# A change to a kernel

A Trainium2 kernel in raw Bass. Each change is traced through the code before it is run; then its result is given, and at the end why.

## The inputs

From the reference program:

~~~python
D_MODEL = 1024
BATCH = 1
SEQ = 256
DEPTH = 2
N_MIXERS = 2
N_POOL_GROUPS = 4
POOL_GROUP = D_MODEL // N_POOL_GROUPS
POOL_WINDOWS = (2, 4, 8, 16)
N_HEADS = 16
QK_NOPE = 64
QK_ROPE = 32
V_HEAD = 64
Q_LORA = D_MODEL // 4
KV_LORA = D_MODEL // 8
ROPE_THETA = 10000.0
D_FF = 11 * D_MODEL // 4
Q_BLOCK = 128
EPS = 1e-6
N_MOD = 9
N_POOL_LAYERS = (DEPTH + 1) // 2
N_MLA_LAYERS = DEPTH // 2
ATTN_SCALE = (QK_NOPE + QK_ROPE) ** -0.5
DEPTH_2 = 1
N_HEADS_A = 8
N_KV_HEADS_A = 2
HEAD_DIM_A = 64
IDX_HEADS = 8
IDX_DIM = 64
TOPK_MAX = 256
CONV_CH = 512
CONV_WIDTH = 31
N_MEM = 256
MEM_HEADS = 4
MEM_HEAD_DIM = 128
N_BRANCHES = 3
N_GROUPS = 4
EXPERTS_PER_GROUP = 8
N_EXPERTS = N_GROUPS * EXPERTS_PER_GROUP
TOP_K_INNER = 2
D_FF_EXPERT = 256
IN_COLS = sum(SPLIT_SIZES)
_drawn_inputs = setup_inputs
def setup_inputs(seed=0):
    out = dict(first_inputs(seed))
    for name, value in second_inputs(seed + 1).items():
        if name != "x":
            out[name + "_2"] = value
    return out
def setup_inputs(seed=0):
    import zlib
    import numpy as np
    out = dict(_drawn_inputs(seed))
    spreads = {}
    factors = {'pool_b': 2.883,
     'mla_q_norm': 4.269,
     'g_mix_2': 3.305,
     'b_gate_2': 8.0,
     'g_qa_2': 8.0,
     'g_ka_2': 8.0,
     'g_idx_k_2': 5.437,
     'conv_b_2': 8.0,
     'ln_g_2': 15.05,
     'ln_b_2': 37.712,
     'g_mem_2': 8.0,
     'g_qm_2': 8.0,
     'g_km_2': 8.0,
     'b_rg_2': 64.0,
     'b_re_2': 58.167,
     'g_ffn_2': 7.681}
    for name, (base, spread) in spreads.items():
        noise = np.random.default_rng([zlib.crc32(name.encode()), seed]).standard_normal(out[name].shape)
        drawn = base * np.exp(spread * noise) if base else spread * noise
        out[name] = __import__('jax').numpy.asarray(drawn.astype(out[name].dtype))
    for name, factor in factors.items():
        out[name] = (out[name] * factor).astype(out[name].dtype)
    return out
~~~

## The kernel

This version passes the check below. Parts that the changes do not touch are left out, as marked.

~~~python
from contextlib import ExitStack
import numpy as np
import concourse.bass as bass
from concourse import mybir
F32 = mybir.dt.float32
F32R = mybir.dt.float32r
I32 = mybir.dt.int32
AF = mybir.ActivationFunctionType
ALU = mybir.AluOpType
AX_X = mybir.AxisListType.X
P = 128
T = 2
S = 256
# ... lines 14 to 19 left out
NUNIT = 6
# ... lines 21 to 30 left out
AB = [4, 5]
# ... lines 32 to 41 left out
class Values:
    def __init__(self):
        self.n, self.of, self.final = 0, {}, False
    def put(self, *name):
        self.n += 1
        if name:
            self.same(*name)
        return 1
    def same(self, *name):
        if self.final:
            assert self.of[name] == self.n, name
        else:
            assert name not in self.of, name
            self.of[name] = self.n
# ... lines 56 to 68 left out
        self.unit_at = self.chunk_at = self.split_at = 0
        self.later, self.rate, self.after = Later(), 1.5, None
        self.holder = {}
    def wait_ge(self, sem, value):
        if value > self.top.get(sem.name, 0):
            self.e.wait_ge(sem, value)
            self.top[sem.name] = value
    def own(self):
        self.wait_ge(self.sem, self.values.n)
    def frees(self, bank, sem, values, *name):
        self.holder[bank] = (sem, values, name)
    def take(self, bank):
        if bank in self.holder:
# ... lines 82 to 87 left out
class Later:
    def __init__(self):
        self.steps, self.left = [], 0.0
    def add(self, step, name=None):
        self.steps.append([step, next(step), name])
    def one(self):
        step, weight, name = self.steps[0]
        weight = next(step, None)
# ... lines 96 to 108 left out
def plan(I):
    chunks, units = [], []
    def rows(key, w, k0, kk, c0, n, conv=True):
        v = w.rearrange("(k p) n -> p k n", p=P)[:, k0:k0 + kk, c0:c0 + n]
        chunks.append((key, [(v, 0)], kk, n, conv))
    def block(key, w, c0, n, K=KD):
# ... lines 115 to 168 left out
    for m, (key, pieces, kk, n, conv) in enumerate(chunks):
# ... lines 170 to 172 left out
def build(nc, I, out_ap):
    ctx = ExitStack()
    with ctx:
# ... lines 176 to 179 left out
        pe_done, act_done, dve_done = sem("pe_done"), sem("act_done"), sem("dve_done")
        tp, ta, tv = Values(), Values(), Values()
        PS = ctx.enter_context(nc.psum_tensor("banks", [P, 8, 512], F32))
        PB = [PS[:, i, :] for i in range(8)]
        raw = [sb(f"raw{i}", [P, CHUNK]) for i in range(NRAW)]
        uh = [sb(f"uh{i}", [P, UNIT], F32R) for i in range(NUNIT)]
        ul = [sb(f"ul{i}", [P, UNIT], F32R) for i in range(NUNIT)]
# ... lines 187 to 198 left out
        full = sb("full", [P, 2, 512])
# ... lines 200 to 203 left out
        st = sb("st", [P, 278])
# ... lines 205 to 259 left out
        lat = xf[:, 0:832].rearrange("p (a b) -> p a b", b=416)
        qr = A(T, 1536)
        kr = A(T, 1536)
        vr = A(T, 1024)
        cqT = xf[:, 1024:1536].rearrange("p (a b) -> p a b", b=S)
        ckT = xf[:, 1536:1792]
# ... lines 266 to 272 stand in the diff
        A = Arena(XN_END)
        QK = A(T, 19, 64)
        V = A(T, 128)
        QM_AT = A.at
        QM = A(T, 4, 128)
# ... lines 278 to 315 left out
        kv_units = [u for u, un in enumerate(units) if chunks[un[0]][0] == ("kv",)]
        k_end, v_end = kv_units[4], kv_units[7] + 1
        unit_of = {}
        for u, (m, h, kk, n) in enumerate(units):
# ... lines 320 to 323 left out
        for m, c in enumerate(chunks):
            fills[m % NRAW] += 16 * len(c[1])
            landed.append(fills[m % NRAW])
        def take_unit(eng, key):
            u = eng.unit_at
            m, h, kk, n = units[u]
            assert chunks[m][0][:len(key)] == key, (chunks[m][0], key)
            assert m == eng.chunk_at, (m, eng.chunk_at, key)
            eng.unit_at += 1
            eng.chunk_at += h
            return u, kk, n
        def take_raw(eng, key):
            m = eng.chunk_at
            k, pieces, kk, n, conv = chunks[m]
            assert k[:len(key)] == key and not conv, (k, key)
            eng.chunk_at += 1
            return m, raw[m % NRAW][:, 0:kk * n].rearrange("p (k n) -> p k n", n=n)
        def stream(sp, lo, hi):
            for m in range(lo, hi):
# ... lines 343 to 347 left out
                key, pieces, kk, n, conv = chunks[m]
# ... lines 349 to 357 left out
        def split_high(act, upto):
            while may_split(act, upto):
                u = act.split_at
                m, h, kk, n = units[u]
                w, r = kk * n, u % NUNIT
                act.wait_ge(ring[m % NRAW], landed[m])
                if u >= NUNIT:
                    act.wait_ge(pe_done, tp("used", u - NUNIT))
                act.e.activation(uh[r][:, 0:w], raw[m % NRAW][:, h * w:(h + 1) * w], AF.Copy).then_inc(
                    act_done, ta.put("hi", u))
                act.split_at += 1
        def split_low(dve, upto):
            while may_split(dve, upto):
                u = dve.split_at
                m, h, kk, n = units[u]
                w, r = kk * n, u % NUNIT
                dve.wait_ge(act_done, ta("hi", u))
                dve.e.tensor_tensor(ul[r][:, 0:w], raw[m % NRAW][:, h * w:(h + 1) * w], uh[r][:, 0:w].bitcast(F32),
                                    ALU.subtract).then_inc(dve_done, tv.put("lo", u))
                dve.split_at += 1
        def units_act(act, key, K, mid=None):
            k = 0
            while k < K:
                split_high(act, act.unit_at + NUNIT - 1)
                u, kk, n = take_unit(act, key)
# ... lines 383 to 385 left out
                split_high(act, u + NUNIT - 1)
# ... lines 387 to 389 left out
            split_high(act, act.unit_at + NUNIT - 2)
        def held_act(act, key, held, ahead=0):
# ... lines 392 to 395 left out
        def held_dve(dve, key, held, ahead=0):
# ... lines 397 to 400 left out
        def units_dve(dve, key, K, mid=None):
# ... lines 402 to 431 left out
        def linear(pe, key, K, lhi, llo, ready, banks, first=True, last=True, mid=None, tiles=T, done=None):
# ... lines 433 to 446 left out
        def linear_by_tile(pe, key, held, k0, K, lhi, llo, ready, banks, begin=True, mid=None, done=None,
                           mid_at=None):
# ... lines 449 to 470 left out
        def keep_busy(pe, b, n):
            pe.take(b)
            pe.wait_ge(loaded("ident"), 16)
            pe.wait_ge(loaded("sum4"), 16)
            for _ in range(n):
                pe.e.matmul(PB[b][:, 0:P], ident[:, :], sum4[:, :], start=True, stop=True)
# ... lines 477 to 504 left out
        def ada_copy_act(act, a, b, buf):
            act.wait_ge(pe_done, tp("ada_p", a))
            act.own()
            act.e.activation(buf, PB[b], AF.Copy).then_inc(act_done, ta.put("ada_c", a))
# ... lines 509 to 591 left out
        def rstd_dve(dve, q, dst, ss, n, weight=1.0, o=0):
            c, w = ss.shape[-1], weight * n ** 0.5
            r, a = st[:, 160 + o:160 + o + c], st[:, 192:192 + c]
            dve.own()
            dve.wait_ge(act_done, ta("root", q))
            dve.e.reciprocal(r, r).then_inc(dve_done, tv.put())
            dve.own()
            dve.e.scalar_tensor_tensor(a, ss, n * EPS, r, ALU.add, ALU.mult).then_inc(dve_done, tv.put())
            dve.own()
            dve.e.scalar_tensor_tensor(a, a, -0.5 * w, r, ALU.mult, ALU.mult).then_inc(dve_done, tv.put())
            dve.own()
            dve.e.scalar_tensor_tensor(dst, a, 1.5 * w, r, ALU.add, ALU.mult).then_inc(dve_done, tv.put("rstd", q))
        def rstd_act(act, q, ss, n, o=0):
            act.wait_ge(dve_done, tv("eps"))
            act.own()
            act.e.activation(st[:, 160 + o:160 + o + ss.shape[-1]], ss, AF.Sqrt, bias=eps_col(n)).then_inc(
                act_done, ta.put("root", q))
        def squares_act(act, dst, src, *name, junk=full[:, :, :].rearrange("p a b -> p (a b)")):
            act.own()
            act.e.activation(junk, src, AF.Square, accum_out=dst).then_inc(act_done, ta.put(*name))
# ... lines 612 to 623 left out
        def turn_pe(pe, q, K, src, ready, bk=(4, 5, 6, 7), diag=False, last=("tl",), by=None):
# ... lines 625 to 641 left out
        def full_parts(g):
            return full[:, g % 2, :].rearrange("p (k n) -> p k n", n=S)
        def plain_act(act, q, K, dst, bk=(4, 5, 6, 7)):
            for g in range(K // 2):
                act.wait_ge(pe_done, tp("T", q, g))
                act.e.activation(dst[:, 2 * g:2 * g + 2, :], bank_parts(bk[g % 4]), AF.Copy).then_inc(
# ... lines 648 to 654 left out
        def scaled_act(act, q, K, dst):
            for g in range(K // 2):
                act.wait_ge(dve_done, tv("tf", q, g))
                act.e.activation(dst[:, 2 * g:2 * g + 2, :], full_parts(g), AF.Copy).then_inc(
                    act_done, ta.put("th", q, g))
                split_high(act, act.unit_at + g + 1)
# ... lines 661 to 664 left out
        def scaled_dve(dve, q, K, dst_h, dst_l, scale, bias, bk=(4, 5, 6, 7)):
            for g in range(K // 2):
                dve.wait_ge(pe_done, tp("T", q, g))
                dve.own()
                for k in range(2):
                    tf = dve.e.tensor_scalar(full_parts(g)[:, k, :], bank_parts(bk[g % 4])[:, k, :], scale(2 * g + k),
                                             bias(2 * g + k), ALU.mult, ALU.add)
                    tf.then_inc(dve_done, tv.put())
                tv.same("tf", q, g)
                split_low(dve, dve.unit_at + g)
# ... lines 675 to 694 left out
        def pre_dve(dve, s):
            dve.later.flush()
            if s:
# ... lines 698 to 700 left out
                split_low(dve, dve.unit_at)
# ... lines 702 to 711 left out
        def post_dve(dve, s, weight, *name):
# ... lines 713 to 718 left out
            update_dve(dve, s, weight)
        def update_dve(dve, s, weight):
            rstd_dve(dve, ("post", s), st[:, 6:8], st[:, 4:6], D, weight)
# ... lines 722 to 725 left out
        def modulated(q):
            return lambda k: ab[:, q, 0, k:k + 1], lambda k: ab[:, q, 1, k:k + 1]
# ... lines 728 to 737 left out
        def edge_part(t, g):
            return full[:, g // 2, (g % 2) * 256:(g % 2) * 256 + 256].rearrange("p (k n) -> p k n", n=P)
# ... lines 740 to 751 left out
        def edge_ready(pe, q):
            return lambda k, t: pe.wait_ge(dve_done, tv("tl", q, t, k // 2))
        def edge_pe(pe, s, q, key, banks, done):
            keep_busy(pe, EDGE_BANKS[3], 16)
# ... lines 756 to 762 stand in the diff
                    act_done, ta.put("th", q, t, g))
            def x_root(t):
                rstd_act(act, ("diag", q, t), st[:, 104 + t:105 + t], D, o=2 + t)
            act.wait_ge(loaded("sum4"), 16)
            act.e.activation(st[:, 258:259], sum4[:, 0:1], AF.Sqrt).then_inc(act_done, ta.put())
            for t in range(T):
                act.wait_ge(pe_done, tp("y", s, t))
                squares_act(act, st[:, 100 + t:101 + t], ypsum2(t), "sq", s, t, junk=y_junk)
                rstd_act(act, ("post", s, t), st[:, 100 + t:101 + t], D, o=t)
            act.wait_ge(dve_done, tv("x", s, 0))
            squares_act(act, st[:, 104:105], x[:, 0, :], junk=xn[:, 0, :])
            x_root(0)
            high(0, 0)
            high(0, 1)
            act.wait_ge(dve_done, tv("x", s, 1))
            squares_act(act, st[:, 105:106], x[:, 1, :], junk=xn[:, 1, :])
            x_root(1)
            for t in range(T):
                for g in range(2 - 2 * t, 4):
                    high(t, g)
# ... lines 783 to 790 stand in the diff
                dve.own()
                for k in (2 * g, 2 * g + 1):
                    dve.e.tensor_scalar(edge_part(t, g)[:, k % 2, :], PB[b][:, (k % 2) * P:(k % 2 + 1) * P], scale(k),
                                        bias(k), ALU.mult, ALU.add).then_inc(dve_done, tv.put())
                tv.same("tf", q, t, g)
# ... lines 796 to 803 left out
            def x_rstd(t):
                rstd_dve(dve, ("diag", q, t), st[:, 106 + t:107 + t], st[:, 104 + t:105 + t], D, o=2 + t)
# ... lines 806 to 812 left out
            def y_rstd(t):
                rstd_dve(dve, ("post", s, t), st[:, 102 + t:103 + t], st[:, 100 + t:101 + t], D, weight, o=t)
# ... lines 815 to 833 left out
            scaled(1, 2)
            low(1, 1)
            scaled(1, 3)
# ... lines 837 to 843 stand in the diff
            def spread(b):
                pe.wait_ge(dve_done, tv("ug", q, b, 1))
                pe.take(6)
# ... lines 847 to 863 left out
            for b in range(nb):
                hb = up_banks(b)
                if b or not begun:
                    linear(pe, up(b), KD, lh, ll, ready, [[hb[0]], [hb[1]]],
# ... lines 868 to 876 left out
        def ffn_act(act, q, nb, up, down, between, tail=None, begun=False, edge=False):
            def spread(b):
# ... lines 879 to 881 left out
                act.e.activation(gT_h[b % 2][:, :, :], PB[6][:, :].rearrange("p (a b) -> p a b", b=S),
                                 AF.Copy).then_inc(act_done, ta.put("gh", q, b))
            for b in range(nb):
# ... lines 885 to 889 left out
                for t in range(T):
                    if b == 0 and begun:
                        act.wait_ge(pe_done, tp("h", q, 0, t))
                    act.e.activation(sg[:, t, :], PB[up_banks(b)[t]][:, 0:256], AF.Silu).then_inc(
                        act_done, ta.put("silu", q, b, t))
# ... lines 895 to 903 left out
        def ffn_dve(dve, q, nb, up, down, between, combine=False, tail=None, begun=False, edge=False):
# ... lines 905 to 910 left out
            for b in range(nb):
# ... lines 912 to 915 left out
                for t in range(T):
                    dve.wait_ge(act_done, ta("silu", q, b, t))
# ... lines 918 to 988 left out
        def start_pe(pe):
            pe.wait_ge(loaded("ident"), 16)
            pe.wait_ge(loaded("c"), 16)
            pe.e.transpose(PB[7][:, 0:8], stk0, ident[0:8, 0:8]).then_inc(pe_done, tp.put("cT"))
# ... lines 993 to 1008 left out
        def start_act(act):
            act.wait_ge(pe_done, tp("cT"))
# ... lines 1011 to 1065 left out
        def kv_pe(pe):
            ready = parts_ready(pe, "mem")
# ... lines 1068 to 1081 left out
        def kv_act(act):
# ... lines 1083 to 1087 left out
            for t in range(T):
                act.e.activation(KM[:, t, :], PB[4 + t], AF.Copy).then_inc(act_done, ta.put("k", t))
# ... lines 1090 to 1093 left out
            split_high(act, act.unit_at + 1)
            ada_copy_act(act, ADA_POOL[0], POOL_BANKS[0], START_BUFS[0])
            for g in range(4):
                act.wait_ge(pe_done, tp("T", 1, g))
                for k in range(2):
                    kk = 2 * g + k
                    act.e.activation(hp[:, kk, 8:264], bank_parts(g)[:, k, :], AF.Identity, bias=ab[:, 1, 1, kk:kk + 1],
                                     scale=ab[:, 1, 0, kk:kk + 1]).then_inc(act_done, ta.put())
                ta.same("tf", 1, g)
            ada_copy_act(act, ADA_POOL[1], POOL_BANKS[1], START_BUFS[1])
            act.end = v_end + 2
            split_high(act, act.unit_at + 5)
            post_act(act, 1, "pool")
        def v_act(act):
            units_act(act, ("kv",), KD)
            act.wait_ge(pe_done, tp("v"))
            for t in range(T):
                act.e.activation(VM[:, t, :], PB[4 + t], AF.Copy).then_inc(act_done, ta.put("v", t))
            act.end = main_units
        def kv_dve(dve):
# ... lines 1114 to 1124 left out
            split_low(dve, dve.unit_at)
            pool_scale_dve(dve, *pool_w, (2, 3))
            pool_dve(dve)
            for n, a in enumerate(ADA_POOL):
                ada_end_dve(dve, a, POOL_BANKS[n])
            split_low(dve, dve.unit_at + 2)
# ... lines 1131 to 1133 left out
        def pool_pe(pe, m, w):
# ... lines 1135 to 1142 left out
            for g in range(4):
                if g == 1:
                    for n, a in enumerate(ADA_POOL):
# ... lines 1146 to 1153 left out
            tp.same("pool")
# ... lines 1155 to 1162 left out
        def pool_dve(dve):
            for g in range(4):
                src, n = hp[:, 2 * g:2 * g + 2, :], 272
                dve.wait_ge(act_done, ta("tf", 1, g))
                for i in range(g + 1):
# ... lines 1168 to 1171 left out
                    dve.e.tensor_tensor(dst[:, :, 0:n], src[:, :, 0:n], src[:, :, sh:sh + n], ALU.add).then_inc(
                        dve_done, tv.put())
                    src = dst
# ... lines 1175 to 1177 left out
                for c in (0, S - h) if g else (0,):
                    e = src[:, :, o + c:o + c + h]
# ... lines 1180 to 1182 left out
                dve.e.scalar_tensor_tensor(zT[:, 2 * g:2 * g + 2, :], src[:, :, o:o + S], 0.5 / h,
                                           hp[:, 2 * g:2 * g + 2, 8:264], ALU.mult, ALU.subtract).then_inc(
                    dve_done, tv.put("z", g))
        def rope_dve(dve, v, nh, half, cos, sin, tmp):
            x1, x2 = v[:, :, 0:half], v[:, :, half:2 * half]
            c = cos.unsqueeze(1).to_broadcast([P, nh, half])
            s = sin.unsqueeze(1).to_broadcast([P, nh, half])
            a, b = (v_[:, 0:nh * half].rearrange("p (h d) -> p h d", d=half) for v_ in tmp)
            dve.own()
            dve.e.tensor_tensor(a, x2, s, ALU.mult).then_inc(dve_done, tv.put())
            dve.e.tensor_tensor(b, x1, s, ALU.mult).then_inc(dve_done, tv.put())
            dve.own()
            dve.e.tensor_tensor(x1, x1, c, ALU.mult).then_inc(dve_done, tv.put())
            dve.e.tensor_tensor(x2, x2, c, ALU.mult).then_inc(dve_done, tv.put())
            dve.own()
            dve.e.tensor_tensor(x1, x1, a, ALU.subtract).then_inc(dve_done, tv.put())
            dve.e.tensor_tensor(x2, x2, b, ALU.add).then_inc(dve_done, tv.put())
        class Heads:
            def __init__(self, q, nh, hd, vd, q_row, k_row, kshare, v_row, o_row, scale, pr, pT, masked=False):
                self.q, self.nh, self.hd, self.vd = q, nh, hd, vd
                self.q_row, self.k_row, self.kshare, self.v_row, self.o_row = q_row, k_row, kshare, v_row, o_row
                self.scale, self.pr, self.pT, self.masked = scale, pr, pT, masked
                self.weight = 2.2 if masked else 1.6
                self.m2 = [st[:, 96:98], st[:, 98:100]]
                self.sums, self.rs = st[:, 64:64 + 2 * nh], st[:, 224:224 + 2 * nh]
# ... lines 1208 to 1214 stand in the diff
                for t in range(T):
                    mm = pe.e.transpose(PB[6][0:hd, S + t * P:S + (t + 1) * P], A.k_row(h // A.kshare, t), ident[:, :])
                mm.then_inc(pe_done, tp.put("qkT", q, h))
                pe.frees(6, act_done, ta, "qk", q, h)
            def one(h):
                i, b = h % 2, AB[h % 2]
                pe.wait_ge(act_done, ta("qk", q, h))
                pe.take(b)
                for t in range(T):
                    mm = pe.e.matmul(PB[b][:, t * S:(t + 1) * S], qk[i][0:hd, t * P:(t + 1) * P], qk[i][0:hd, S:2 * S],
# ... lines 1225 to 1251 left out
            for h in range(A.nh + 3):
                yield A.weight
# ... lines 1254 to 1265 left out
        def heads_act(act, A):
            q, hd = A.q, A.hd
            for h in range(A.nh + 3):
                yield A.weight
                if h < A.nh:
# ... lines 1271 to 1273 left out
                    act.e.activation(qk[h % 2][0:hd, :], PB[6][0:hd, :], AF.Copy).then_inc(act_done, ta.put("qk", q, h))
                if 1 <= h <= A.nh:
# ... lines 1276 to 1280 left out
                    for t in range(T):
                        src = full[:, i, t * S:(t + 1) * S] if A.masked else PB[AB[i]][:, t * S:(t + 1) * S]
                        act.e.activation(A.pr[i][:, t * S:(t + 1) * S], src, AF.Exp, bias=A.m2[i][:, t:t + 1],
                                         scale=A.scale, accum_out=A.sums[:, 2 * k + t:2 * k + t + 1]).then_inc(
                            act_done, ta.put())
                    ta.same("exp", q, k)
                if 2 <= h <= A.nh + 1:
# ... lines 1288 to 1291 left out
                    act.e.activation(A.pT[k % 2], PB[7][:, :], AF.Copy).then_inc(act_done, ta.put("pT", q, k))
            yield 1.2
        def heads_dve(dve, A, extra=None):
            q, vd = A.q, A.vd
            for h in range(A.nh + 3):
                yield A.weight
                if extra is not None:
                    extra()
                if 1 <= h <= A.nh:
# ... lines 1301 to 1311 left out
                    dve.e.tensor_scalar(A.m2[i], A.m2[i], -A.scale, None, ALU.mult).then_inc(
# ... lines 1313 to 1322 left out
                        A.o_row(t)[:, hb * n0:(hb + 1) * n0, :], PB[YB[t][hb]].rearrange("p (h d) -> p h d", d=vd),
                        rv[:, hb * n0:(hb + 1) * n0, t:t + 1].to_broadcast([P, n0, vd]), ALU.mult).then_inc(
                        dve_done, tv.put("o", q, t, hb))
        MLA = Heads("mla", 16, 96, 64, lambda h, t: qrv[:, t, h, :], lambda h, t: krv[:, t, h, :], 1,
# ... lines 1327 to 1344 stand in the diff
                                        ident[:, :])
# ... lines 1346 to 1357 stand in the diff
                                         start=True, stop=True)
                        if (t, c) == (1, 1):
                            mm.then_inc(pe_done, tp.put("raw", m))
                            tp.same("kv", n, t, c)
                        else:
                            mm.then_inc(pe_done, tp.put("kv", n, t, c))
# ... lines 1364 to 1371 stand in the diff
                        m, w = wq[k]
                        pe.wait_ge(ring[m % NRAW], landed[m])
                        mm = pe.e.matmul(PB[b][:, :], cqT[:, k, t * P:(t + 1) * P], w[:, 0, c * 512:(c + 1) * 512],
                                         start=(k == 0), stop=(k == 1))
                    mm.then_inc(pe_done, tp.put("q", t, c))
                    if c == 1:
                        pe.frees(b, dve_done, tv, "q", t, c)
                    else:
# ... lines 1380 to 1386 stand in the diff
            keep_busy(pe, 0, 9)
            linear(pe, ("mo",), KD - 2, lh, ll, parts_ready(pe, "mo"), YB, last=False)
# ... lines 1389 to 1395 stand in the diff
                    act.own()
                    act.e.activation(full[:, t, a:a + n], PB[t][:, a:a + n], AF.Square, scale=n ** -0.5,
                                     accum_out=st[:, 10 + 2 * t + c:11 + 2 * t + c]).then_inc(act_done, ta.put())
# ... lines 1399 to 1441 stand in the diff
            for t in range(T):
                rope_dve(dve, lat[:, t, 384:416].rearrange("p (h d) -> p h d", h=1), 1, 16, ropeC[:, 0, t, :],
                         ropeC[:, 1, t, :], tmp4)
# ... lines 1445 to 1459 stand in the diff
            units_dve(dve, ("mo",), KD - 2)
            held_dve(dve, ("mo",), 2, 4)
        PAIRS = [(1, 3), (0, 2)]
        f64 = lambda a: a.rearrange("p (h d) -> p h d", d=64)
        QA = Heads("qa", 8, 64, 64, lambda h, t: QK[:, t, h, :], lambda h, t: QK[:, t, 8 + h, :], 4,
                   lambda c, h: V[:, c, h * 64:(h + 1) * 64],
                   lambda t: om[:, t, :].rearrange("p (h d) -> p h d", d=64), 0.125, pr6, pT6, masked=True)
        QMEM = Heads("qm", 4, 128, 128, lambda h, t: QM[:, t, h, :], lambda h, t: KMv[:, t, h, :], 1,
# ... lines 1468 to 1479 left out
        NORMS = {"ki": (lambda t: QK[:, t, 10:11, :], 1, 64, [(0, 1, gqk[:, 2:3, :])]),
                 "qa": (lambda t: QK[:, t, 0:10, :], 10, 64, [(0, 8, gqk[:, 0:1, :]), (8, 2, gqk[:, 1:2, :])]),
                 "qm": (lambda t: QM[:, t, :, :], 4, 128, [(0, 4, gqm[:, 0:1, :])]),
                 "km": (lambda t: KMv[:, t, :, :], 4, 128, [(0, 4, gqm[:, 1:2, :])])}
# ... lines 1484 to 1495 left out
        def norm_dve(dve, q, ready):
# ... lines 1497 to 1499 left out
            for t in range(T):
                yield nh * hd * 2.1e-3
                ready()
# ... lines 1503 to 1506 left out
            tv.same("ss", q)
            yield 1.5
            rstd_dve(dve, ("norm", q), rr, ss, hd)
            for t in range(T):
# ... lines 1511 to 1514 left out
                for a, n, g in gains:
# ... lines 1516 to 1518 left out
                    dve.e.tensor_tensor(v(t)[:, a:a + n, :], v(t)[:, a:a + n, :], g.to_broadcast([P, n, hd]),
                                        ALU.mult).then_inc(dve_done, tv.put("normed", q, t, a))
        def rope_steps_dve(dve, key, a, n, ready):
            for t in range(T):
                yield n * 0.22
                dve.wait_ge(loaded("rope32"), 16)
                ready()
                rope_dve(dve, QK[:, t, a:a + n, :], n, 32, rp32[:, 0, t, :], rp32[:, 1, t, :],
                         [ht[:, 0:512], ht[:, 512:1024]])
                tv.same("rope", key, t)
        INDEX_REST = (0.6,) + (0.8,) * 16 + (1.4,)
        def index_pe(pe):
            def turn(h):
                for t in range(T):
                    pe.wait_ge(dve_done, tv("rope", "ki" if h < 0 else "qi", 1))
# ... lines 1534 to 1537 left out
            def score_of(h):
# ... lines 1539 to 1541 left out
                for t in range(T):
                    mm = pe.e.matmul(PB[b][:, t * S:(t + 1) * S], qk[i][0:64, t * P:(t + 1) * P], pr6[0][0:64, 0:S],
# ... lines 1544 to 1556 left out
        def index_act(act):
            def turned(h):
# ... lines 1559 to 1561 left out
                act.e.activation(pr6[0][0:64, 0:S] if h < 0 else qk[h % 2][0:64, 0:S], PB[6][0:64, 0:S],
                                 AF.Copy).then_inc(act_done, ta.put("ix", h))
            def relu(h):
                act.wait_ge(pe_done, tp("ixs", h))
                if h < 2:
                    act.wait_ge(dve_done, tv("rope", "qi", 1))
                else:
                    act.wait_ge(dve_done, tv("ixa", h - 2))
                act.e.activation(pT6[h % 2], PB[AB[h % 2]], AF.Relu, scale=0.125).then_inc(
# ... lines 1571 to 1635 left out
        def taps_act(act, taps, n):
            for i, (k, j) in taps.some(n):
                act.wait_ge(dve_done, tv("o", "qa", 1, 0))
                if i >= 8:
                    act.wait_ge(pe_done, tp("tap", i - 8))
                act.e.activation(dg[i % 8], ident[:, :], AF.Copy, scale=cw[:, k, j:j + 1]).then_inc(
# ... lines 1642 to 1664 left out
        def gates_pe(pe, g, c, mid=None):
# ... lines 1666 to 1672 left out
            for t, b in enumerate(PAIRS[0]):
                pe.frees(b, act_done, ta, "gate", g, c, t)
        def gates_act(act, g, c, mid=None):
            units_act(act, ("gt",), KD, mid=mid)
            act.wait_ge(pe_done, tp("gate", g, c))
            for t, b in enumerate(PAIRS[0]):
# ... lines 1679 to 1699 left out
        def mix_pe(pe):
# ... lines 1701 to 1717 left out
            for n in range(len(PROJ)):
# ... lines 1719 to 1723 left out
                for t, b in enumerate(banks):
# ... lines 1725 to 1727 left out
                    pe.later.add(idle(0.22, 0.22))
                elif n == 3:
                    pe.later.add(idle(8 * 0.22, 8 * 0.22))
                    pe.later.add(index_pe(pe))
# ... lines 1732 to 1738 stand in the diff
            pe.later.flush("qa")
# ... lines 1740 to 1746 stand in the diff
            tp.same("ht")
            taps = Taps(PE_LIST)
            pe.after = lambda: taps_pe(pe, taps, 3)
            branch_pe(pe, "oa", 0)
            turn_pe(pe, "om", 4, om_part, lambda: pe.wait_ge(dve_done, tv("o", "qm", 1, 0)))
            keep_busy(pe, 0, 9)
# ... lines 1753 to 1763 left out
            keep_busy(pe, 0, 18)
            turn_pe(pe, "ln", 4, om_part, lambda: pe.wait_ge(dve_done, tv("ln", 1)), last=("lnf",), by=(act_done, ta))
            keep_busy(pe, 0, 6)
            branch_pe(pe, "ln", 1)
            keep_busy(pe, 7, 20)
# ... lines 1769 to 1772 left out
        def mix_act(act):
            def conv_turned():
                for k0, b in ((0, 5), (2, 6)):
                    act.wait_ge(pe_done, tp("uT", k0))
                    act.wait_ge(dve_done, tv("u0"))
                    act.e.activation(uT[:, k0:k0 + 2, 30:286], bank_parts(b), AF.Copy).then_inc(
                        act_done, ta.put("uT", k0))
            for n in range(len(PROJ)):
                if n == 0:
                    edge_act(act, 5, "mix", ("pj",), silu=False)
# ... lines 1783 to 1785 left out
                for t in range(T):
                    if n == 0:
                        act.wait_ge(pe_done, tp("pj", 0, t))
                    src = PB[PAIRS[n % 2][t]]
                    if n == 0:
                        out = act.e.activation(ca[:, t, :], src, AF.Copy)
                    elif n == 1:
                        out = act.e.activation(full[:, t, :], src, AF.Sigmoid)
                    elif n == 2:
                        act.e.activation(QK[:, t, 10, :], src[:, 0:64], AF.Copy).then_inc(act_done, ta.put())
                        out = act.e.activation(wi[:, t, :], src[:, 64:72], AF.Copy, scale=8 ** -0.5)
                    elif n == 3:
                        out = act.e.activation(QK[:, t, 11:19, :], f64(src), AF.Copy)
                    elif n == 4:
                        out = act.e.activation(QK[:, t, 0:8, :], f64(src), AF.Copy)
                    elif n == 5:
                        act.e.activation(QK[:, t, 8:10, :], f64(src[:, 0:128]), AF.Copy).then_inc(act_done, ta.put())
                        out = act.e.activation(V[:, t, :], src[:, 128:256], AF.Copy)
                    else:
                        out = act.e.activation(QM[:, t, :, :], src.rearrange("p (h d) -> p h d", d=128), AF.Copy)
# ... lines 1806 to 1812 left out
                elif n == 5:
                    act.later.add(norm_act(act, "qa"))
                    act.later.add(idle(10 * 0.22, 10 * 0.22))
                    act.later.add(heads_act(act, QA), "qa")
# ... lines 1817 to 1819 left out
            act.later.flush("qa")
            plain_act(act, "oa", 4, bh)
            act.later.add(norm_act(act, "qm"))
            act.later.add(norm_act(act, "km"))
            act.later.add(heads_act(act, QMEM), "qm")
            for c in range(2):
                gates_act(act, 1, c)
            act.later.flush("qm")
            ta.same("ht")
# ... lines 1829 to 1837 left out
            for g in range(2):
                act.wait_ge(pe_done, tp("T", "ln", g))
                for k in range(2):
                    act.e.activation(full_parts(g)[:, k, :], bank_parts(4 + g)[:, k, :], AF.Silu,
                                     bias=col("ln_b_2", 2 * g + k), scale=col("ln_g_2", 2 * g + k)).then_inc(
                        act_done, ta.put())
                ta.same("lnf", "ln", g)
                act.own()
                act.e.activation(bh[:, 2 * g:2 * g + 2, :], full_parts(g), AF.Copy).then_inc(
# ... lines 1847 to 1850 left out
        def mix_dve(dve):
# ... lines 1852 to 1856 left out
            for n in range(len(PROJ)):
                if n == 0:
                    edge_dve(dve, 5, "mix", ("pj",), 0.5, lambda k: col("g_mix_2", k), lambda k: 0.0)
# ... lines 1860 to 1863 left out
                if n == 1:
                    for t in range(T):
                        dve.wait_ge(act_done, ta("pj", 1, t))
                        dve.e.tensor_tensor(ca[:, t, :], ca[:, t, :], full[:, t, :], ALU.mult).then_inc(
# ... lines 1868 to 1874 left out
                elif n == 5:
                    dve.later.add(norm_dve(dve, "qa", lambda: dve.wait_ge(act_done, ta("pj", 5, 1))))
# ... lines 1877 to 1882 left out
            dve.later.add(norm_dve(dve, "qm", lambda: dve.wait_ge(act_done, ta("pj", 6, 1))))
            dve.later.add(norm_dve(dve, "km", lambda: dve.wait_ge(act_done, ta("v", 1))))
# ... lines 1885 to 1995 left out
        def route_act(act):
            for t in range(T):
                act.wait_ge(dve_done, tv("x", 6, t))
                squares_act(act, st[:, 4 + t:5 + t], x[:, t, :], "xsq", "moe", t)
                if t == 0:
                    act.wait_ge(pe_done, tp("T", "hf", 0, 1))
                    act.e.activation(hf_part(0, 1), hf_bank(0, 1), AF.Copy).then_inc(act_done, ta.put("hf", 0, 1))
# ... lines 2003 to 2009 left out
        def route_dve(dve):
# ... lines 2011 to 2017 left out
            def normed(t):
# ... lines 2019 to 2104 left out
        def back_act(act, g, b=7):
# ... lines 2106 to 2109 left out
            act.e.activation(selT[g % 2], PB[b][:, 0:S], AF.Copy).then_inc(act_done, ta.put())
            act.e.activation(share[g % 2], PB[b][:, S:264], AF.Copy).then_inc(act_done, ta.put("back", g))
# ... lines 2112 to 2120 left out
        def gathered_act(act, g, q, b=7):
# ... lines 2122 to 2124 left out
            act.e.activation(GH[g % 2][:, 4 * q:4 * q + 4, :], PB[b].rearrange("p (k n) -> p k n", n=P),
                             AF.Copy).then_inc(act_done, ta.put("high", g, q))
# ... lines 2127 to 2163 left out
        def y_act(act, g, h):
# ... lines 2165 to 2167 left out
            act.e.activation(y_high(g, h), as_high(PB[2 * (g % 2) + h], y_high(g, h)), AF.Copy).then_inc(
# ... lines 2169 to 2233 left out
        def experts_act(act):
            def spread(b):
# ... lines 2236 to 2238 left out
                act.e.activation(gT_h[b % 2][:, :, 0:P], PB[6][:, 0:256].rearrange("p (a b) -> p a b", b=P),
                                 AF.Copy).then_inc(act_done, ta.put("ueh", b))
# ... lines 2241 to 2378 left out
        def gpsimd(e):
            pool = Engine(e, None, None, 0)
            def load(name, dst, src):
                pool.e.dma_start(dst, src).then_inc(loaded(name), 16)
# ... lines 2383 to 2514 left out
~~~

## The check

Each version is built for the chip and then run in the instruction-level simulator with its race detector on. The run must end, and the outputs must be finite and agree with the reference within bounds. A version can fail by a data race, a semaphore race, a deadlock, NaN or inf, wrong values, a read of memory that it has not written, or a refusal by the build. The simulator fills memory that was never written with NaN and refuses most reads of bytes that still belong to an earlier tile.

## Change 1, to the kernel above

~~~diff
--- before.py
+++ after.py
@@ -266,7 +266,7 @@
         ropeC = A(2, T, 16)
         qk = [wide_bufs[0], wide_bufs[1]]
         pr4 = [wide_bufs[2], A(512)]
-        tmp4 = [qk[0], pr4[0]]
+        tmp4 = [full[:, 0, :], full[:, 1, :]]
         pT4 = [G[0][:, 0:512], G[0][:, 512:1024]]
         krv = kr.rearrange("p t (h d) -> p t h d", d=96)
         qrv = qr.rearrange("p t (h d) -> p t h d", d=96)
@@ -756,7 +756,7 @@
             edge_turn_pe(pe, q, 0)
             linear_by_tile(pe, key, 4, 0, KD, lh, ll, edge_ready(pe, q), banks,
                            mid=lambda: edge_turn_pe(pe, q, 1), mid_at=3, done=done)
-        def edge_act(act, s, q, key, silu):
+        def edge_act(act, s, q, key, silu, more=True):
             def high(t, g):
                 act.wait_ge(dve_done, tv("tf", q, t, g))
                 act.e.activation(edge_columns(hh, t, g), edge_part(t, g), AF.Copy).then_inc(
@@ -783,8 +783,9 @@
                 if t == 0 and silu:
                     silu_table_act(act)
             held_act(act, key, 4)
-            split_high(act, act.unit_at + NUNIT - 2)
-        def edge_dve(dve, s, q, key, weight, scale, bias):
+            if more:
+                split_high(act, act.unit_at + NUNIT - 2)
+        def edge_dve(dve, s, q, key, weight, scale, bias, more=True):
             def scaled(t, g):
                 b = EDGE_BANKS[g]
                 dve.wait_ge(pe_done, tp("T", q, t, g))
@@ -837,7 +838,8 @@
             low(1, 2)
             low(1, 3)
             held_dve(dve, key, 4)
-            split_low(dve, dve.unit_at + NUNIT - 2)
+            if more:
+                split_low(dve, dve.unit_at + NUNIT - 2)
         def up_banks(b):
             return AB if b else (YB[0][0], YB[0][1])
         def ffn_pe(pe, q, nb, up, down, ready, between, tail=None, begun=False, edge=False):
@@ -1208,7 +1210,7 @@
         def heads_pe(pe, A, ready):
             q, hd, vd = A.q, A.hd, A.vd
             def zero(h):
-                ready()
+                ready(h)
                 pe.take(6)
                 for t in range(T):
                     pe.e.transpose(PB[6][0:hd, t * P:(t + 1) * P], A.q_row(h, t), ident[:, :])
@@ -1327,18 +1329,23 @@
                     lambda c, h: vr[:, c, h * 64:(h + 1) * 64],
                     lambda t: xn[:, t, :].rearrange("p (h d) -> p h d", d=64), 96 ** -0.5, pr4, pT4)
         LAT = ((0, 256), (256, 128))
-        LAT_BANKS = (6, 7, 5)
+        LAT_BANKS, LAT_ORDER = (6, 7, 5), (2, 0, 1)
+        Q_FIRST = 5
+        Q_GROUPS = ((0, Q_FIRST), (Q_FIRST, 16))
+        def lat_root(t, c):
+            return st[:, 16 + 2 * t + c:17 + 2 * t + c]
         QB = [[4, 5, 7], [0, 1, 2]]
         def xn_part(t, k):
             return xn[:, t, k * P:(k + 1) * P]
         def mla_pe(pe):
             edge_pe(pe, 3, 4, ("mi",), [[0], [1]], ("lat",))
             for t in range(T):
-                pe.frees(t, dve_done, tv, "latn", t)
-            keep_busy(pe, 2, 16)
-            for t in range(T):
-                pe.wait_ge(dve_done, tv("latn", t))
-                for k, b in enumerate(LAT_BANKS):
+                pe.frees(t, dve_done, tv, "rstd", ("lat", t))
+            keep_busy(pe, 2, 4)
+            for t in range(T):
+                pe.wait_ge(dve_done, tv("lat", t))
+                for k in LAT_ORDER:
+                    b = LAT_BANKS[k]
                     if t == 0:
                         pe.take(b)
                     mm = pe.e.transpose(PB[b][:, t * P:(t + 1) * P], lat[:, t, k * P:(k + 1) * P],
@@ -1346,12 +1353,13 @@
                     if t == 1:
                         mm.then_inc(pe_done, tp.put("latT", k))
                         pe.frees(b, dve_done, tv, "cT", k)
+            keep_busy(pe, 2, 2)
             pe.wait_ge(dve_done, tv("cT", 2))
             for n, nm in enumerate(("mla_w_uk", "mla_w_uv")):
                 m, w = take_raw(pe, (nm,))
                 pe.wait_ge(ring[m % NRAW], landed[m])
-                for t in range(T):
-                    for c in range(2):
+                for c in range(2):
+                    for t in range(T):
                         b = YB[t][c]
                         pe.take(b)
                         mm = pe.e.matmul(PB[b][:, :], ckT[:, t * P:(t + 1) * P], w[:, 0, c * 512:(c + 1) * 512],
@@ -1364,8 +1372,9 @@
                         pe.frees(b, act_done, ta, "kv", n, t, c)
             pe.later.flush()
             wq = [take_raw(pe, ("uq",)) for _ in range(2)]
-            for t in range(T):
-                for c in range(3):
+            pe.wait_ge(dve_done, tv("cT", 1))
+            for c in range(3):
+                for t in range(T):
                     b = QB[t][c]
                     pe.take(b)
                     for k in range(2):
@@ -1380,7 +1389,7 @@
                         pe.frees(b, act_done, ta, "q", t, c)
             for m, w in wq:
                 tp.same("raw", m)
-            pe.later.add(heads_pe(pe, MLA, lambda: pe.wait_ge(dve_done, tv("qrope", 1))))
+            pe.later.add(heads_pe(pe, MLA, lambda h: pe.wait_ge(dve_done, tv("qrope", int(h >= Q_FIRST), 1))))
             pe.later.flush()
             keep_busy(pe, AB[1], 9)
             turn_pe(pe, "mo", KD, xn_part, lambda: pe.wait_ge(dve_done, tv("o", "mla", 1, 1)))
@@ -1389,7 +1398,7 @@
             linear_by_tile(pe, ("mo",), 2, KD - 2, KD, lh, ll, parts_ready(pe, "mo"), YB, begin=False, done=("y", 4))
             edge_frees(pe, 4)
         def mla_act(act):
-            edge_act(act, 3, 4, ("mi",), silu=False)
+            edge_act(act, 3, 4, ("mi",), silu=False, more=False)
             for t in range(T):
                 act.wait_ge(pe_done, tp("lat", t))
                 for c, (a, n) in enumerate(LAT):
@@ -1399,43 +1408,47 @@
                 rstd_act(act, ("lat", t), st[:, 10 + 2 * t:12 + 2 * t], 1, 2 * t)
             for n, nm in enumerate(("mla_w_uk", "mla_w_uv")):
                 skip_raw(act, (nm,))
-                for t in range(T):
-                    for c in range(2):
+                for c in range(2):
+                    for t in range(T):
                         src = PB[YB[t][c]]
                         act.wait_ge(pe_done, tp("kv", n, t, c))
+                        act.wait_ge(dve_done, tv("rstd", ("lat", t)))
                         if n == 0:
                             kc = act.e.activation(krv[:, t, 8 * c:8 * c + 8, 0:64],
-                                                  src.rearrange("p (h d) -> p h d", d=64), AF.Copy)
+                                                  src.rearrange("p (h d) -> p h d", d=64), AF.Copy,
+                                                  scale=lat_root(t, 1))
                         else:
-                            kc = act.e.activation(vr[:, t, c * 512:(c + 1) * 512], src, AF.Copy)
+                            kc = act.e.activation(vr[:, t, c * 512:(c + 1) * 512], src, AF.Copy, scale=lat_root(t, 1))
                         kc.then_inc(act_done, ta.put("kv", n, t, c))
+                        if n == 1:
+                            split_high(act, act.unit_at + 2 * c + t)
             act.later.flush()
             for k in range(2):
                 skip_raw(act, ("uq",))
-            for t in range(T):
-                for c in (0, 2):
+            for c in (0, 2):
+                for t in range(T):
                     act.wait_ge(pe_done, tp("q", t, c))
-                    act.e.activation(qr[:, t, c * 512:(c + 1) * 512], PB[QB[t][c]], AF.Copy).then_inc(
-                        act_done, ta.put("q", t, c))
+                    act.e.activation(qr[:, t, c * 512:(c + 1) * 512], PB[QB[t][c]], AF.Copy,
+                                     scale=lat_root(t, 0)).then_inc(act_done, ta.put("q", t, c))
             act.later.add(heads_act(act, MLA))
             act.later.flush()
             plain_act(act, "mo", KD, hh)
             units_act(act, ("mo",), KD - 2)
             held_act(act, ("mo",), 2, 4)
         def mla_dve(dve):
-            edge_dve(dve, 3, 4, ("mi",), 0.5, *modulated(4))
-            for t in range(T):
-                rstd_dve(dve, ("lat", t), st[:, 16 + 2 * t:18 + 2 * t], st[:, 10 + 2 * t:12 + 2 * t], 1, o=2 * t)
-                dve.own()
-                for c, (a, n) in enumerate(LAT):
-                    dve.e.tensor_scalar(lat[:, t, a:a + n], PB[t][:, a:a + n], st[:, 16 + 2 * t + c:17 + 2 * t + c],
-                                        None, ALU.mult).then_inc(dve_done, tv.put())
-                dve.e.tensor_copy(lat[:, t, 384:416], PB[t][:, 384:416]).then_inc(dve_done, tv.put("latn", t))
-            for k, b in enumerate(LAT_BANKS):
+            edge_dve(dve, 3, 4, ("mi",), 0.5, *modulated(4), more=False)
+            for t in range(T):
+                dve.wait_ge(pe_done, tp("lat", t))
+                dve.e.tensor_copy(lat[:, t, :], PB[t][:, 0:416]).then_inc(dve_done, tv.put("lat", t))
+            for k in LAT_ORDER:
                 dve.wait_ge(pe_done, tp("latT", k))
-                dve.e.tensor_scalar(cqT[:, k, :] if k < 2 else ckT, PB[b][:, 0:S],
+                dve.e.tensor_scalar(cqT[:, k, :] if k < 2 else ckT, PB[LAT_BANKS[k]][:, 0:S],
                                     col("mla_q_norm", k) if k < 2 else col("mla_kv_norm", 0), None,
                                     ALU.mult).then_inc(dve_done, tv.put("cT", k))
+                if k == 2:
+                    for t in range(T):
+                        rstd_dve(dve, ("lat", t), st[:, 16 + 2 * t:18 + 2 * t], st[:, 10 + 2 * t:12 + 2 * t], 1,
+                                 o=2 * t)
             for nm in ("mla_w_uk", "mla_w_uv"):
                 skip_raw(dve, (nm,))
             dve.wait_ge(loaded("rope16"), 16)
@@ -1445,15 +1458,20 @@
                 dve.own()
                 dve.e.tensor_copy(krv[:, t, :, 64:96], lat[:, t, 384:416].unsqueeze(1).to_broadcast([P, 16, 32])).then_inc(
                     dve_done, tv.put("krope", t))
+            split_low(dve, dve.unit_at + 3)
             dve.later.flush()
             for k in range(2):
                 skip_raw(dve, ("uq",))
-            for t in range(T):
-                dve.wait_ge(pe_done, tp("q", t, 1))
-                dve.e.tensor_copy(qr[:, t, 512:1024], PB[QB[t][1]]).then_inc(dve_done, tv.put("q", t, 1))
-                dve.wait_ge(act_done, ta("q", t, 2))
-                rope_dve(dve, qrv[:, t, :, 64:96], 16, 16, ropeC[:, 0, t, :], ropeC[:, 1, t, :], tmp4)
-                tv.same("qrope", t)
+            for g, (a, b) in enumerate(Q_GROUPS):
+                if g:
+                    for t in range(T):
+                        dve.wait_ge(pe_done, tp("q", t, 1))
+                        dve.e.tensor_scalar(qr[:, t, 512:1024], PB[QB[t][1]], lat_root(t, 0), None, ALU.mult).then_inc(
+                            dve_done, tv.put("q", t, 1))
+                for t in range(T):
+                    dve.wait_ge(act_done, ta("q", t, 2 * g))
+                    rope_dve(dve, qrv[:, t, a:b, 64:96], b - a, 16, ropeC[:, 0, t, :], ropeC[:, 1, t, :], tmp4)
+                    tv.same("qrope", g, t)
             dve.later.add(heads_dve(dve, MLA))
             dve.later.flush()
             plain_dve(dve, "mo", KD, hh, hl)
@@ -1732,7 +1750,7 @@
                 elif n == 5:
                     pe.later.add(norm_idle("qa"))
                     pe.later.add(idle(10 * 0.22, 10 * 0.22))
-                    pe.later.add(heads_pe(pe, QA, lambda: pe.wait_ge(dve_done, tv("rope", "qa", 1))), "qa")
+                    pe.later.add(heads_pe(pe, QA, lambda h: pe.wait_ge(dve_done, tv("rope", "qa", 1))), "qa")
             for g in (0, 2):
                 for c in range(2):
                     gates_pe(pe, g, c, conv_turn if (g, c) == (0, 0) else None)
@@ -1740,7 +1758,7 @@
             turn_pe(pe, "oa", 4, om_part, lambda: pe.wait_ge(dve_done, tv("o", "qa", 1, 0)))
             pe.later.add(norm_idle("qm"))
             pe.later.add(norm_idle("km"))
-            pe.later.add(heads_pe(pe, QMEM, lambda: pe.wait_ge(dve_done, tv("normed", "km", 1, 0))), "qm")
+            pe.later.add(heads_pe(pe, QMEM, lambda h: pe.wait_ge(dve_done, tv("normed", "km", 1, 0))), "qm")
             for c in range(2):
                 gates_pe(pe, 1, c)
             pe.later.flush("qm")
~~~

### Trace

1. Hunks in order.
- `tmp4` moves from `qk[0], pr4[0]` to `full[:, 0, :], full[:, 1, :]`.
- `edge_act` and `edge_dve` gain `more`; the closing `split_high`/`split_low` become conditional.
- `heads_pe`: `ready(h)`.
- New `LAT_ORDER`, `Q_FIRST = 5`, `Q_GROUPS`, `lat_root` (st columns 16..19).
- `mla_pe`: banks 0 and 1 are freed by `rstd ("lat", t)`; the transposes wait on `tv("lat", t)` in order 2, 0, 1; new `keep_busy(pe, 2, 2)`; kv and q loops run c outermost; new wait on `cT 1`; heads wait on `qrope` per group.
- `mla_act`: `more=False`; kv and q copies take `scale=lat_root`; new wait on `rstd`; new `split_high`.
- `mla_dve`: `more=False`; a plain copy of PB[t][:, 0:416] replaces rstd and scale; rstd moves behind `cT 2`; new `split_low`; rope in two head groups.
- QA and QMEM: `lambda h`.

2. The removed block in `mla_dve` and its waits. The old loop began with `rstd_dve(dve, ("lat", t), ...)`, which holds `dve.wait_ge(act_done, ta("root", q))`. ScalarE puts `root ("lat", t)` in `rstd_act`, after its two Square reads of `PB[t][:, a:a + n]` (each preceded by `act.own()`, and `rstd_act` starts with `act.own()`). So the old VectorE reads of PB[t] came strictly after ScalarE's reads of PB[t]. That wait is gone from this spot; it reappears only after `cT 2`.

3. The new copy. VectorE runs `dve.wait_ge(pe_done, tp("lat", t))` and then `tensor_copy(lat[:, t, :], PB[t][:, 0:416])`. ScalarE runs `act.wait_ge(pe_done, tp("lat", t))` and then `activation(full[:, t, a:a + n], PB[t][:, a:a + n], AF.Square, ...)` for (a, n) = (0, 256), (256, 128).
- t = 0: both engines are released by the same `pe_done` value and both read bank 0, all 128 partitions, columns 0:416 against 0:384.
- t = 1: the same on bank 1.
Does an earlier wait separate them? The last waits of `edge_dve` concern `low`, whose `act_done` values (`th`) are put in `edge_act`, before the squares. ScalarE has no wait on `tv("lat", t)`: its printed waits before the squares are `tp("lat", t)` and `act.own()`. Lines 1399 to 1407 lie partly between hunks and are unchanged; `tv("lat", t)` is a new name, so no unchanged line waits on it. The Trainium skill, "PSUM — Partial Sum Buffer", states that two engines on the same bank and quadrant at once collide, a ScalarE read with a VectorE read included, whether or not the columns coincide. The two reads are unordered on every schedule: a PSUM bank conflict on banks 0 and 1.

4. Release of banks 0 and 1. `pe.frees(t, dve_done, tv, "rstd", ("lat", t))`: the name matches `tv.put("rstd", q)` with q = ("lat", t). That put follows the wait on `root`, hence ScalarE's squares, and its `dve.own()` calls cover the VectorE copy. A later TensorE write through `pe.take` is thus behind both readers. Cycle? rstd needs `root`, which needs `tp("lat", t)` only; it sits after `cT 2`, which needs `latT 2`, put before any take of banks 0 and 1. No cycle.

5. Transposes. With t = 1 the puts go `latT 2`, `latT 0`, `latT 1`; VectorE consumes in the same `LAT_ORDER`, banks 5, 6, 7, using `LAT_BANKS[k]`. `lat` is xf[0:832], `cqT` xf[1024:1536], `ckT` xf[1536:1792]: disjoint. The kv matmuls wait on `cT 2`; the q matmuls wait on `cT 1`, the last put, so `cT 0` is counted too. `keep_busy(pe, 2, 2)` takes bank 2 right after another `keep_busy` on bank 2, with no new reader between; the order there is TensorE's own matmul order.

6. Algebra. rstd is one value per token. Tokens sit on partitions of PB for tile t in the kv and q outputs, so scaling after the matmul by `lat_root(t, 1)` (kv latent, st 17 and 19) and `lat_root(t, 0)` (q latent, st 16 and 18) equals scaling before. Column 384:416 stays unscaled as before. A [128,1] pointer as `scale` is within what the Trainium skill, "ScalarE: Activation LUTs", describes; whether the builder accepts a pointer scale with `AF.Copy` is shown by `taps_act`, which builds `AF.Copy, scale=cw[:, k, j:j + 1]`, an SBUF pointer of the same form. ScalarE reads st 16..19 after `tv("rstd", ("lat", t))`; the q copies follow those waits in queue order.

7. `tmp4` in `full`. ScalarE writes `full[:, t, 0:384]` as junk in the squares. VectorE's first rope writes `full[:, 0, 0:16]` and `full[:, 1, 0:16]` after both `rstd_dve` calls, which wait on `root ("lat", 1)`; that closes the write-after-write. Widest use: group 1, 11 heads × 16 = 176 of 512 columns. MLA is unmasked, so `heads_act` reads PB, not `full`. What `act.later.flush()` and `dve.later.flush()` run here is left out, so their use of `full` is not judged. The move is needed since head 0 now writes `qk[0]` while group 1 ropes.

8. Query groups. A head is 96 columns. Group 0, heads 0..4, covers 0:480, inside chunk c = 0, waited by `ta("q", t, 0)`. Group 1, heads 5..15, covers 480:1536: head 5's rope columns are 544:576 (chunk 1, VectorE's own write, covered by `dve.own()` in `rope_dve`), its columns 480:512 are chunk 0; chunk 2 is waited by `ta("q", t, 2)`. TensorE's head h ≥ 5 waits on `qrope 1 1`, which includes all of these. Heads 0..4 need `krv`: `krope` precedes `qrope 0 1`, and `ta("q", 1, 0)` follows all kv copies, so k and v are ordered transitively. Banks: c = 1 uses 5 and 1, evacuated by VectorE after group 0; head 1 uses AB[1] = 5 through `pe.take`, held by `tv("q", 0, 1)`, which VectorE reaches without TensorE's heads. Bank 7 is held by `ta("q", 0, 2)`, put before `heads_act`.

9. Splits. The dropped splits are replaced by `split_high` up to `unit_at + 3` (2c + t = 0, 1, 2, 3) and `split_low(dve, dve.unit_at + 3)`. `split_low` waits on `hi u`, which comes after n = 1 kv copies; these need TensorE's kv matmuls, which wait on `cT 2`, and rstd; `cT 2` and rstd are both earlier than that point on VectorE. `may_split` and the ring waits in `stream` are left out: whether `uq` chunks need a raw slot freed by a split cannot be decided from the printed lines.

10. Weighing. The first new access in program order is the copy of PB[0][:, 0:416], unordered against ScalarE's Square reads of the same bank; the `root` wait that separated them was removed, and the conflict stands on every schedule. It is read against read, so a pass remains possible if only write conflicts are counted. The other places close or rest on unprinted lines and come later. The forecast is a PSUM bank conflict between VectorE and ScalarE on bank 0.

Verdict before the run: it fails with a data race (chance of passing: 17 in 100).

### Result

The version failed with a data race.

~~~text
PsumBankConflict: PSUM bank conflict (core 0): Activation READ(banks) and the earlier DVE READ(banks) both use PSUM bank 0, partitions 0-31, and nothing orders them: the earlier instruction is DVE instruction #836 and engine Activation is only synchronized with DVE instructions through #833.
Prior Instruction I-15035 : DVE TensorCopy wait:S[pe_done]>=324 out=[dt.float32@arena_set:[[10816, 128], [1, 416]]] in=[dt.float32@banks_set:[[4096, 128], [1, 416]]]  update:S[dve_done]++1
Current Instruction I-11099 : ACT Activation wait:S[act_done]>=397 out=[dt.float32@full_set:[[1024, 128], [1, 256]], dt.float32@st_set+10:[[278, 128], [1, 1]]] in=[dt.float32@banks_set:[[4096, 128], [1, 256]], 0, 0.0625, 0] func=ActivationFunctionType.Square  update:S[act_done]++1
~~~

## Trying a fix

Step 3 of the trace found this: DVE #836 is the copy of `PB[0][:, 0:416]`, the ACT instruction the Square over columns 0:256, both released by `tp("lat", 0)`. The squares have to follow `tv("lat", t)`; reading `lat` instead of `PB[t]` cures banks 0 and 1 and keeps the early copy.

~~~diff
--- before.py
+++ after.py
@@ -1401,8 +1401,8 @@
             edge_act(act, 3, 4, ("mi",), silu=False, more=False)
             for t in range(T):
-                act.wait_ge(pe_done, tp("lat", t))
+                act.wait_ge(dve_done, tv("lat", t))
                 for c, (a, n) in enumerate(LAT):
                     act.own()
-                    act.e.activation(full[:, t, a:a + n], PB[t][:, a:a + n], AF.Square, scale=n ** -0.5,
+                    act.e.activation(full[:, t, a:a + n], lat[:, t, a:a + n], AF.Square, scale=n ** -0.5,
                                      accum_out=st[:, 10 + 2 * t + c:11 + 2 * t + c]).then_inc(act_done, ta.put())
                 rstd_act(act, ("lat", t), st[:, 10 + 2 * t:12 + 2 * t], 1, 2 * t)
~~~

ScalarE no longer touches banks 0 and 1 here, and each Square follows the copy that fills its source. The copy needs only `tp("lat", t)` and earlier VectorE work, so no cycle arises. VectorE's later rope writes only columns 384:416 of `lat`, outside the squares, and follows `root`. The remaining risk is a fault hidden so far: the use of `full` as `tmp4`, the longer life of st 16 to 19, or the new splits against the ring. A pass is likelier. Chance of passing: 77 in 100.

The patched version passed the check.

The run bears out that the wait on `tv("lat", t)` orders the squares behind the copy, with no cycle (simulator only, not run on a chip). The try says that the squares have to follow `tv("lat", t)` and that reading `lat` is the cure; that is too strict. Either order of the two reads of a bank would remove the conflict. With this wait in place the squares could still read `PB[t]`; reading `lat` in addition takes ScalarE off the two banks. The patch cures the fault. It gives up the overlap of ScalarE's squares of a tile with VectorE's copy of the same tile; the early copy stays. `pe.frees(t, dve_done, tv, "rstd", ("lat", t))` now holds banks 0 and 1 longer than their last reader, the copy, needs. The try's other risks, partly on left-out lines, gave no error.

## Why change 1 failed

The rule is in the message and in the Trainium skill, "PSUM — Partial Sum Buffer": two engines must not use one bank and quadrant at once, reads included. By that page an overlap on a chip raises `PSUM_COLLISION` and the colliding reads mostly return wrong data (not run). In the original kernel `dve.wait_ge(act_done, ta("root", q))` in `rstd_dve` held VectorE's reads behind the squares; the change moved that call behind `cT 2`.

The trace in hindsight. The forecast was right. Step 3 decided it, on the lost `root` wait found in step 2. Three details are false, and none changes the result. Step 2 says that `rstd_act` starts with `act.own()`; it starts with the wait on `tv("eps")`, and `act.own()` comes second, still before the Sqrt. For the same reason step 4 is wrong that `root` needs `tp("lat", t)` only: it needs `tv("eps")` as well. Step 3 calls lines 1399 to 1407 unchanged, but line 1401 in the new file's count, the `edge_act` call, gains `more=False`. The doubt in step 10, "only write conflicts are counted", is settled: the message reports READ against READ. Step 3's bank 1 case was not reached, since the run stopped at bank 0; the repair covers both values of t. Steps 7 and 9 rested on left-out lines (`later.flush`, `may_split`, `stream`), and steps 4 and 8 on the partly printed `take`. The patched version keeps that code, the release of banks 0 and 1 by `rstd ("lat", t)` included, so in the simulator the places of steps 4, 7, 8 and 9 raise no fault. With the squares moved to SBUF, its pass no longer tests that release against ScalarE's reads of the banks.

To carry over. When a normalisation step is moved behind a PSUM evacuation, list the cross-engine waits that move with it. Then check whether two engines now use the same bank and quadrant with nothing that orders them, for instance because ScalarE and VectorE both wait only on the same TensorE value. Two reads conflict too.
